# A change to a kernel

A Trainium2 kernel in raw Bass. Each change is traced through the code before it is run; then its result is given, and at the end why.

## The inputs

From the reference program:

~~~python
D_MODEL = 1024
BATCH = 1
SEQ = 512
DEPTH = 1
DEC_BATCH = 8
DEC_SEQ = 4
PAST_LEN = 4096
PAGE_SIZE = 128
W_MIX = 512
N_BRANCH = 4
RG_BLOCKS = 8
RG_BLOCK = W_MIX // RG_BLOCKS
RG_CONV = 4
RG_C = 8.0
CONF_CONV = 31
POOL_WINDOWS = (2, 4, 8, 16)
POOL_GROUPS = len(POOL_WINDOWS)
POOL_GW = W_MIX // POOL_GROUPS
POOL_BUF = max(POOL_WINDOWS) - 1
SC_CONV = 3
D_FF = -(-8 * D_MODEL // (3 * 256)) * 256
IN_COLS = 8 * W_MIX + N_BRANCH * D_MODEL
ALPHA = (2 * DEPTH) ** 0.25
BETA = (8 * DEPTH) ** -0.25
LN_EPS = 1e-5
kernel_name = "hybrid_rglru_conformer_pool_shortconv_decode_step"
~~~

The reference program's inputs, by name, type and shape:

~~~text
x_prompt: float32 [1, 512, 1024]
x_sample: float32 [8, 4, 1024]
state_rglru_h: float32 [1, 8, 512]
state_rglru_conv: float32 [1, 8, 3, 512]
state_conformer_conv: float32 [1, 8, 30, 512]
state_pool: float32 [1, 8, 15, 512]
state_shortconv: float32 [1, 8, 2, 512]
w_in: float32 [1, 1024, 8192]
rg_conv_w: float32 [1, 4, 512]
rg_conv_b: float32 [1, 512]
rg_w_a: float32 [1, 8, 64, 64]
rg_b_a: float32 [1, 512]
rg_w_x: float32 [1, 8, 64, 64]
rg_b_x: float32 [1, 512]
rg_lambda: float32 [1, 512]
cf_conv_w: float32 [1, 31, 512]
cf_conv_b: float32 [1, 512]
cf_ln_g: float32 [1, 512]
cf_ln_b: float32 [1, 512]
pool_w: float32 [1, 4, 128, 128]
pool_scale: float32 [1, 512]
sc_conv_w: float32 [1, 3, 512]
w_branch: float32 [1, 4, 512, 1024]
w_out: float32 [1, 1024, 1024]
ln1_g: float32 [1, 1024]
ln1_b: float32 [1, 1024]
w_ff_gate: float32 [1, 1024, 2816]
w_ff_up: float32 [1, 1024, 2816]
w_ff_down: float32 [1, 2816, 1024]
ln2_g: float32 [1, 1024]
ln2_b: float32 [1, 1024]
~~~

## The kernel

This version passes the check below. Parts that the changes do not touch are left out, as marked.

~~~python
from contextlib import ExitStack
import concourse.bass as bass
from concourse import mybir
F32 = mybir.dt.float32
F32R = mybir.dt.float32r
ALU = mybir.AluOpType
ACT = mybir.ActivationFunctionType
ds = bass.ds
P = 128
D = 1024
W = 512
SEQ = 512
B, T = 8, 4
NT = SEQ + B * T
HALF = NT // 2
FF = 2816
KD, KW, KF = D // P, W // P, FF // P
RING = 4
# ... lines 19 to 24 left out
BRANCH_ORDER = (3, 2, 0, 1)
U_MIX = KW * 8
# ... lines 27 to 42 left out
V_CFG, V_CFLB, V_PSC = V_CFB + 1, V_CFB + 2, V_CFB + 3
# ... lines 44 to 46 left out
class Chain:
    def __init__(self, eng, sem):
        self.eng, self.sem, self.base, self.local = eng, sem, 0, 0
        self.start = 0
    def link(self, ins):
        ins.then_inc(self.sem, 1)
        self.local += 1
        return self.base + self.local
    def after(self, value):
        self.eng.wait_ge(self.sem, value)
    def enter(self, i, per):
        self.start += self.local if isinstance(self.base, int) else 0
        self.base, self.local, self.per = i * per + self.start, 0, per
# ... lines 60 to 62 left out
        self.base, self.local = self.start, 0
    def flush(self):
        self.start += self.local
        self.base, self.local = self.start, 0
def build(nc, i_, o_):
    with ExitStack() as ctx:
        def sem(name):
            return ctx.enter_context(nc.semaphore(name))
        CH = NT * 4
        base = (nc.sbuf_base + 63) // 64 * 64
# ... lines 73 to 90 left out
        raw = [new(f"raw{s}", [P, 8, P], F32) for s in range(RING)]
        w_hi = [new(f"w_hi{s}", [P, 8, P], F32R) for s in range(RING)]
        w_lo = [new(f"w_lo{s}", [P, 8, P], F32R) for s in range(RING)]
# ... lines 94 to 104 left out
        bn = new("bn", [P, SEQ // P + 1, KD, 6], F32)
# ... lines 106 to 110 left out
        S = [at(f"scr{j}", [P, NT], F32, at_s + j * CH) for j in range(4)]
# ... lines 112 to 128 left out
        b_std = at("b_std", [P, NT], F32, at_v)
        b_mean = at("b_mean", [P, NT], F32, at_u + 4 * CH)
# ... lines 131 to 175 left out
        NTILE = SEQ // P
        at_k = at_r + (KF - KD) * CH
        r_tok = at("r_tok", [P, NTILE, D], F32, at_k)
        assert at_k + 4 * NTILE * D <= at_r + KF * CH
        at_t = at_r + 2 * KF * CH
        rs_tok = at("rs_tok", [B * T, D], F32, at_t)
# ... lines 182 to 202 left out
        def has(q, back):
            return not isinstance(q, int) or q >= back
# ... lines 205 to 236 left out
        main = ctx.enter_context(nc.psum_tensor("main", [P, 4, 512], F32))
        aux = ctx.enter_context(nc.psum_tensor("aux", [P, 4, 512], F32))
# ... lines 239 to 243 left out
        def aslot(s):
            return aux[:, 2 * s:2 * s + 2, 0:HALF]
# ... lines 246 to 248 left out
        SPLIT = SEQ // 2
# ... lines 250 to 255 left out
        def halves(ap):
            return ap.rearrange("p (h n) -> p h n", h=2)
# ... lines 258 to 275 left out
        w_hi_ready, w_lo_ready = sem("w_hi_ready"), sem("w_lo_ready")
# ... lines 277 to 284 left out
        dve = sem("dve_steps")
# ... lines 286 to 289 left out
        yc_split, yc_made = sem("yc_split"), sem("yc_made")
# ... lines 291 to 304 left out
        x_sum_ready, x_sum_hi_ready, x_sum_lo_ready = map(
            sem, ("x_sum_ready", "x_sum_hi_ready", "x_sum_lo_ready"))
# ... lines 307 to 317 left out
        g_made_ready, g_hi_ready, g_lo_ready, sums_back, b_read, b_summed = map(
            sem, ("g_made_ready", "g_hi_ready", "g_lo_ready", "sums_back", "b_read", "b_summed"))
# ... lines 320 to 327 left out
        gc11_ready, gc12_ready, gc22_ready = map(sem, ("gc11_ready", "gc12_ready", "gc22_ready"))
        rows_turned, rows_out = sem("rows_turned"), sem("rows_out")
        row_vecs, bn_zero = sem("row_vecs"), sem("bn_zero")
        bn_var, bn_std, bn_scale = sem("bn_var"), sem("bn_std"), sem("bn_scale")
        row_normed, rows_ready, pool_rows = sem("row_normed"), sem("rows_ready"), sem("pool_rows")
        last_done, last_out, vecs_copied = sem("last_done"), sem("last_out"), sem("vecs_copied")
        stored = sem("stored")
        w_in = i_["w_in"].rearrange("a (k p) n -> p (a k) n", p=P)
        w_br = i_["w_branch"].rearrange("a b (k p) n -> p (a b k) n", p=P)
        w_out = i_["w_out"].rearrange("a (k p) n -> p (a k) n", p=P)
# ... lines 338 to 342 left out
        o_x = o_["y_prompt"].rearrange("a (j p) d -> p (a j) d", p=P)
# ... lines 344 to 350 left out
        def _(sp):
            nc.disable_value_cache = True
            def unit(u, s, src):
                if not (isinstance(u, int) and u < RING):
                    sp.wait_ge(w_lo_ready, u - (RING - 1))
                sp.dma_start(raw[s][:, 0:src.shape[1], :], src).then_inc(raw_landed[s], 16)
            def in_col(idx, c):
                return w_in[:, :, ds(IN_ORDER[idx] * W + c * P, P)]
            sp.dma_start(xs_tok[:, :], x_s).then_inc(x_landed[4], 16)
            for j in range(SEQ // P):
                sp.dma_start(x_tok[:, j, :], x_p[:, j, :]).then_inc(x_landed[j], 16)
                if j < 2:
                    half = slice(j * (KD // 2), (j + 1) * (KD // 2))
                    sp.dma_start(raw[0][:, half, :], in_col(0, 0)[:, half, :])\
# ... lines 365 to 387 left out
            for dst, src in small:
                sp.dma_start(dst, src).then_inc(small_landed, 16)
            unit(RING - 1, RING - 1, in_col(RING - 1, 0))
            sp.wait_ge(sm_zeroed, 1)
            for k0, name in ((0, "rg_w_a"), (KW, "rg_w_x")):
                w = i_[name].rearrange("a (c two) i j -> (a two) i c j", two=2)
                for two in range(2):
                    q = slice(64 * two, 64 * two + 64)
                    sp.dma_start(sm_raw[q, k0:k0 + KW, q], w[two]).then_inc(sm_landed, 16)
# ... lines 397 to 410 left out
            def spill(j, part):
                ready, src = ((g_hi_ready, g_made_hi), (g_lo_ready, g_made_lo))[part]
                sp.wait_ge(ready, j + 1)
                sp.dma_start(kept_sums[2 * j + part], src[j][:, :, :].bitcast(F32)).then_inc(spilled[j], 16)
            def bring_back(j, part):
                if part == 0:
                    sp.wait_ge(unit_done, U_MIX + 16)
                elif j < 2:
                    sp.wait_ge(side_done, 3 * KW)
                elif j == 2:
                    sp.wait_ge(bnorm_ready, KW)
                else:
                    sp.wait_ge(ya_ready, KW)
                sp.wait_ge(spilled[j], 2 * 16)
                sp.dma_start((g_sum_hi, g_sum_lo)[part][j][:, :, :].bitcast(F32), kept_sums[2 * j + part])\
                  .then_inc(sums_back, 16)
            for k in range(32):
                q, i, mm = k // 16, k % 16 // 4, k % 4 // 2
                cols = (gate_cols, branch_cols)[k % 2](BRANCH_ORDER[q], i, mm)
# ... lines 430 to 447 left out
            for g in range(GATE_QUADS):
                q, i, u = 2 + g // 4, g % 4, U_QUAD + 4 * g
                n = BRANCH_ORDER[q]
                for mm in range(2):
                    if g and mm == 0:
                        sp.wait_ge(gt4_ready, g)
# ... lines 454 to 458 left out
            sp.wait_ge(h_copied, 1)
            sp.dma_start(rows2(o_["prompt_h"]), h_rows[0:1, :]).then_inc(stored, 16)
            sp.dma_start(rows2(o_["sample_h"]), h_rows[1:1 + B, :]).then_inc(stored, 16)
            sp.wait_ge(gt4_ready, GATE_QUADS)
# ... lines 463 to 469 left out
            for q in range(2):
                sp.wait_ge(w_lo_ready, U_FF + 2 * q + 2)
                for j, w in enumerate((w_g, w_u)):
                    sp.dma_start(raw[2 * q + j][:, :, :], w[:, :, (q + 2) * P:(q + 3) * P])\
                      .then_inc(raw_landed[2 * q + j], 16)
            with sp.Fori(1, QUADS // 2) as i:
                for p in range(2):
                    sp.wait_ge(right_lo_ready, i * 2 + (p - 1))
                    for j, w in enumerate((w_g, w_u)):
                        sp.dma_start(raw[2 * p + j][:, :, :], w[:, :, ds(i * (2 * P) + (p + 2) * P, P)])\
                          .then_inc(raw_landed[2 * p + j], 16)
            for m in range(KD):
                k = 0
                for part, n in enumerate(DOWN_SPLIT):
                    j = 3 * m + part
                    if j < RING:
                        sp.wait_ge(right_lo_ready, QUADS - 1 + j // 2)
                    if j == 2 * RING:
                        sp.wait_ge(stored, 2 * 16)
                        sp.wait_ge(p4_done, QUADS)
                        for dst, name in ((g_row, "ln2_g"), (b_row, "ln2_b")):
                            sp.dma_start(dst[:, :], i_[name].to_broadcast([P, D])).then_inc(row_vecs, 16)
                    unit(U_DOWN + j, j % RING, w_d[:, k:k + n, m * P:m * P + P])
                    k += n
            for rdy, cnt, dst, src in (
                    (rows_ready, 1, o_s, rs_tok[:, :]), (rows_ready, 2, o_x[:, 2, 0:D // 2], r_tok[:, 2, 0:D // 2]),
# ... lines 496 to 506 stand in the diff
        def _(pool):
            pool.memset(ident[:, :], 0.0).then_inc(consts, 1)
            pool.wait_ge(consts, 1)
            pool.affine_select(out=ident[:, :], in_=ident[:, :], compare_op=ALU.not_equal, fill=1.0,
                               base=0, pattern=[[-1, P]], channel_multiplier=1).then_inc(ident_ready, 1)
# ... lines 512 to 524 left out
            def lo(u, s, n):
                pool.wait_ge(w_hi_ready, u + 1)
                pool.tensor_tensor(w_lo[s][:, 0:n, :], raw[s][:, 0:n, :], w_hi[s][:, 0:n, :].bitcast(F32),
                                   ALU.subtract).then_inc(w_lo_ready, 1)
            first = slice(0, KD // 2)
            pool.wait_ge(first_hi_ready, 1)
            pool.tensor_tensor(w_lo[0][:, first, :], raw[0][:, first, :], w_hi[0][:, first, :].bitcast(F32),
                               ALU.subtract).then_inc(first_lo_ready, 1)
            rest = slice(KD // 2, KD)
            pool.wait_ge(w_hi_ready, 1)
            pool.tensor_tensor(w_lo[0][:, rest, :], raw[0][:, rest, :], w_hi[0][:, rest, :].bitcast(F32),
                               ALU.subtract).then_inc(w_lo_ready, 1)
            pool.wait_ge(w_lo_ready, 2)
# ... lines 538 to 572 left out
            for c in range(KW):
                for j in range(8):
                    u = RING + 8 * c + j
                    lo(u, u % RING, 8 if u < U_MIX else (8, KW)[u % 2])
# ... lines 577 to 589 left out
            for u in range(RING):
                lo(U_MIX + RING + u, u, (8, KW)[u % 2])
            pool.wait_ge(bsq_ready, 1)
            after(link(pool.tensor_tensor(bsq[:, 0, :], bsq[:, 0, :], bsq[:, 1, :], ALU.add)))
            link(pool.tensor_tensor(bsq[:, 0, :], bsq[:, 0, :], bsq[:, 2, :], ALU.add))
            after(link(pool.tensor_tensor(bsq[:, 1, :], bconv[:, 0, :], bconv[:, 1, :], ALU.add)))
# ... lines 596 to 604 stand in the diff
                pool.tensor_tensor(dst[:, :, :], raw[s][:, :, :], src_hi[:, :, :].bitcast(F32),
                                   ALU.subtract).then_inc(w_lo_ready, 1)
            def x1_lo(h, k):
                cols = slice(h * HALF, (h + 1) * HALF)
                pool.wait_ge(x1_hi_ready, h * KD + k + 1)
                pool.tensor_tensor(x_lo[:, k, cols], merged[:, k, cols], x_hi[:, k, cols].bitcast(F32),
                                   ALU.subtract).then_inc(x1_lo_ready, 1)
            for u in range(RING):
                lo(U_OUT + u, u, 8)
            for m in range(RING):
                lo_to(U_OUT + RING + m, wx_lo[m], wx_hi[m], m)
            lo(U_FF, 0, 8)
            lo(U_FF + 1, 1, 8)
            for k in range(KD):
                x1_lo(0, k)
                if k % 4 == 3:
                    lo(U_FF + 2 + k // 4, 2 + k // 4, 8)
            for k in range(KD // 2):
                x1_lo(1, k)
            with pool.Fori(0, KD // 4) as i:
# ... lines 625 to 633 stand in the diff
        @block.scalar
        def _(act):
            def hi(u, s):
# ... lines 637 to 640 left out
                act.activation(w_hi[s][:, :, :], raw[s][:, :, :], ACT.Copy).then_inc(w_hi_ready, 1)
            def u_quot(u, s):
                return (u - s) * (16 // RING) + 16
            def in_tile(idx, c, ahead=True):
# ... lines 645 to 649 left out
                if kind == B_VAL:
                    act.wait_ge(glu_made, c + 1)
                    if ahead:
                        act.activation(halves(b_val[:, :]), ps, ACT.Copy).then_inc(out_sem, 1)
# ... lines 654 to 657 left out
                elif kind == B_GATE:
                    act.activation(halves(b_sig[:, :]), ps, ACT.Sigmoid).then_inc(out_sem, 1)
                elif kind == D_C:
                    act.activation(halves(d_c[:, :]), ps, ACT.Copy).then_inc(out_sem, 1)
                elif kind == D_B:
                    act.wait_ge(db_used, c + 1)
                    act.activation(halves(d_b[:, :]), ps, ACT.Copy).then_inc(out_sem, 1)
# ... lines 665 to 674 left out
                elif kind == A_GATE:
                    act.activation(halves(agate[:, c, :]), ps, ACT.Copy).then_inc(out_sem, 1)
# ... lines 677 to 682 left out
            act.activation(w_hi[0][:, 0:KD // 2, :], raw[0][:, 0:KD // 2, :], ACT.Copy).then_inc(first_hi_ready, 1)
# ... lines 684 to 688 left out
            act.wait_ge(w_hi_ready, 1)
# ... lines 690 to 709 left out
            def pack_tails(c):
                act.wait_ge(cin_used, c + 2)
                act.wait_ge(ax_used, c + 2)
                for (buf, w, n0, n1) in ((glu_pad, PAD_B, 0, 240), (cin_pad, PAD_C, 240, 360),
                                         (ax_pad, PAD_A, 360, 384), (dch_pad, PAD_D, 384, 400)):
                    ins = act.activation(steps(packed[:, n0:n1]), sa(buf, w, T, w), ACT.Copy)
                ins.then_inc(rows_packed, 1)
            def store_tails(c):
# ... lines 718 to 723 left out
                cols = ds(c * P, P)
                for dst, r0, r1, src in (
# ... lines 726 to 731 left out
                    act.dma_start(rows3(o_[dst])[r0:r1, cols], src).then_inc(tails_stored, 16)
# ... lines 733 to 741 left out
            def gate(u, s, mm):
                act.wait_ge(unit_done, u + 1)
                act.activation(halves(sig[mm][:, :]), slot(0), ACT.Sigmoid).then_inc(tile_out[0], 1)
# ... lines 745 to 748 left out
            def side(j):
                if j < KW:
                    act.wait_ge(side_done, j + 1)
                    act.activation(halves(pool_t[:, j, :]), aslot(j % 2), ACT.Copy,
                                   scale=miscT[:, j, V_PSC:V_PSC + 1]).then_inc(side_out, 1)
# ... lines 754 to 765 left out
            def g_high(j):
                act.wait_ge(g_made_ready, j + 1)
                act.activation(g_made_hi[j][:, :, :], g_made[j][:, :, :], ACT.Copy).then_inc(g_hi_ready, 1)
# ... lines 769 to 821 left out
            def pairs(q, i, tails=False, jobs=False, to_quads=False):
                u = i * 4 + (U_MIX + 16 * q)
                if to_quads:
# ... lines 825 to 827 left out
                    act.activation(halves(sig[1][:, :]), slot(0), ACT.Sigmoid).then_inc(tile_out[0], 1)
# ... lines 829 to 835 left out
                if tails:
                    pack_tails(KW - 1)
# ... lines 838 to 848 stand in the diff
                    act.wait_ge(bvar_ready, 1)
                    act.activation(b_std[:, :], b_std[:, :], ACT.Sqrt).then_inc(bstd_ready, 1)
# ... lines 851 to 859 left out
                if q == 0 and i == 0:
                    g_high(i)
# ... lines 862 to 866 left out
                if q == 0 and 0 < i < 3:
                    g_high(i)
# ... lines 869 to 872 left out
            act.wait_ge(tile_out[1], U_MIX // 2 + 2)
# ... lines 874 to 925 left out
            for m in range(KD):
                if m < RING:
                    act.wait_ge(raw_landed[m], ((U_OUT + RING) // RING) * 16 + 16)
                    act.wait_ge(unit_done, U_OUT)
                    act.activation(wx_hi[m][:, :, :], raw[m][:, :, :], ACT.Copy).then_inc(w_hi_ready, 1)
# ... lines 931 to 950 left out
            def left_high(q, p):
# ... lines 952 to 956 left out
                act.activation(w_hi[2 * p][:, :, :], raw[2 * p][:, :, :], ACT.Copy).then_inc(left_hi_ready, 1)
            def right_high(q, p):
                act.wait_ge(t3_ready, nth(q, 1))
                if has(q, 2):
                    act.wait_ge(p7_done, nth(q, -1))
                else:
                    act.wait_ge(unit_done, U_FF + 2 * q + 2)
                act.activation(w_hi[2 * p + 1][:, :, :], raw[2 * p + 1][:, :, :], ACT.Copy)\
                   .then_inc(right_hi_ready, 1)
# ... lines 966 to 983 left out
            def silu_2(q, p):
                act.wait_ge(p4_done, nth(q, 1))
                if has(q, 1):
# ... lines 987 to 997 left out
            def quad(q, p, before, after):
# ... lines 999 to 1002 left out
                right_high(after, 1 - p)
                if has(q, 1):
# ... lines 1005 to 1011 left out
            x_sum_high(1)
            act.wait_ge(unit_done, U_FF + 1)
# ... lines 1014 to 1021 stand in the diff
                quad(q, q % 2, q - 1, q + 1)
            with act.Fori(1, QUADS // 2 - 1) as i:
# ... lines 1024 to 1052 left out
            def rows(m):
                act.wait_ge(rows_turned, m + 1)
                act.activation(r_tok[:, :, m * P:m * P + P],
                               aux[:, m % 2, :].rearrange("p (j n) -> p j n", j=NTILE), ACT.Copy)
                act.activation(rs_tok[:, m * P:m * P + P], aux[0:B * T, 2 + m % 2, 0:P], ACT.Copy)\
                   .then_inc(rows_out, 1)
# ... lines 1059 to 1067 left out
            act.wait_ge(row_vecs, 32)
            act.wait_ge(tile_out[0], T_DOWN + KD // 2 + 1)
            act.activation(g_ps, g_row[:, :], ACT.Copy).then_inc(vecs_copied, 1)
            act.wait_ge(rows_out, KD - 1)
            act.activation(b_ps, b_row[:, :], ACT.Copy).then_inc(vecs_copied, 1)
            for n, (j0, j1, c0, c1) in enumerate(LAST):
                act.wait_ge(rows_turned, KD + n)
                ins = act.activation(r_tok[:, j0:j0 + 2, D - P:D],
                                     aux[:, 1 - n, 0:2 * P].rearrange("p (j n) -> p j n", j=2), ACT.Copy)
                if n == 0:
                    ins = act.activation(rs_tok[:, D - P:D], aux[0:B * T, 1, 2 * P:3 * P], ACT.Copy)
                ins.then_inc(rows_out, 1)
                act.wait_ge(bn_var, n + 1)
                act.activation(bn_rs[:, j0:j1, 0:1], bn_mv[:, j0:j1, 1:2], ACT.Sqrt, bias=EPS).then_inc(bn_std, 1)
                act.wait_ge(bn_scale, n + 1)
                for j, c in (((3, 0), (2, D // 2)), ((1, D // 2),))[n]:
                    t = r_tok[:, j, c:D]
                    act.activation(t, t, ACT.Identity, scale=bn_rs[:, j, 0:1], bias=bn_rs[:, j, 1:2])\
                       .then_inc(row_normed, 1)
        @block.tensor
        def _(pe):
            def passes(ps, pairs, last):
                n = len(pairs)
                for k, (wh, wl, xh, xl) in enumerate(pairs):
                    for j, (w, x) in enumerate(((wl, xh), (wh, xl), (wh, xh))):
# ... lines 1093 to 1096 left out
            def unit(u, s, xs, ps_slot, first=True, last=True, n0=0, ready=None):
                pe.wait_ge(w_lo_ready, u + 1)
                n = len(xs)
                for k, (xh, xl) in enumerate(xs):
                    if ready:
                        pe.wait_ge(ready, n0 + k + 1)
                    for j, (w, x) in enumerate(((w_lo, xh), (w_hi, xl), (w_hi, xh))):
# ... lines 1104 to 1130 left out
            def first_unit(h, chunks):
                bank, cols = ((main[:, 0, 0:SPLIT], slice(0, SPLIT)),
                              (main[:, 1, 0:NT - SPLIT], slice(SPLIT, NT)))[h]
                for k in chunks:
                    pe.wait_ge(x_lo_ready, 4 * h + k // 2 + 2)
                    pe.wait_ge(*((first_lo_ready, 1) if k < KD // 2 else (w_lo_ready, 1)))
# ... lines 1137 to 1193 left out
            def side(j):
# ... lines 1195 to 1206 left out
                if j == KW:
                    pe.wait_ge(b_read, 1)
                passes(aslot(j % 2), [(sm_hi[:, t, :], sm_lo[:, t, :], src[:, c, :], src[:, KW + c, :])],
                       True).then_inc(side_done, 1)
            def b_sums():
# ... lines 1212 to 1217 left out
                mm.then_inc(b_summed, 1)
# ... lines 1219 to 1238 left out
            def block_x(k0, h):
                cols = slice(h * HALF, (h + 1) * HALF)
# ... lines 1241 to 1247 left out
            def gate_quad(q, i, xs, branch_ready):
# ... lines 1249 to 1252 left out
                left, right = (w_hi[0], w_lo[0]), (w_hi[1], w_lo[1])
# ... lines 1254 to 1258 left out
                pe.wait_ge(w_lo_ready, u + 1)
                pe.wait_ge(tile_out[0], t2_)
                multiply(bank_a, *left, 0, block_x(0, 0), first=True).then_inc(gp1_done, 1)
# ... lines 1262 to 1266 left out
                multiply(bank_b, *left, KH, block_x(KH, 0), first=True).then_inc(unit_done, 1)
                pe.wait_ge(w_lo_ready, u + 2)
# ... lines 1269 to 1302 left out
            def half_unit(hi_w, lo_w, xs, bank, h, ready=None, n0=0, first=True, last=True, k0=0):
                cols = slice(h * HALF, (h + 1) * HALF)
# ... lines 1305 to 1325 left out
            for h in range(2):
                for m in range(KD):
# ... lines 1328 to 1330 left out
                    if h == 0:
                        pe.wait_ge(w_lo_ready, U_OUT + m + 1)
# ... lines 1333 to 1350 left out
            for j in range(4):
                pe.wait_ge(w_lo_ready, U_FF + j + 1)
# ... lines 1353 to 1372 left out
            for j in range(2, 4):
                half_unit(w_hi[j], w_lo[j], x_in, ff_bank(j, 1), 1).then_inc(unit_done, 1)
# ... lines 1375 to 1380 left out
            def quad(q, p, before):
                bank_a, bank_b, bank_c = main[:, p, 0:HALF], aux[:, p, 0:HALF], main[:, 2 + p, 0:HALF]
                left, right = (w_hi[2 * p], w_lo[2 * p]), (w_hi[2 * p + 1], w_lo[2 * p + 1])
                sums_ = [(w_sum_hi[p][j], w_sum_lo[p][j]) for j in range(3)]
                pe.wait_ge(left_lo_ready, nth(q, 1))
                if has(q, 2):
# ... lines 1387 to 1389 left out
                multiply(bank_a, *left, 0, block_x(0, 1), first=True).then_inc(p1_done, 1)
                pe.wait_ge(t_lo_ready, nth(q, 1, 3))
                if has(q, 2):
                    pe.wait_ge(c12_ready, nth(q, -1))
                else:
                    pe.wait_ge(tile_out[1], T_FF + 2)
                    pe.wait_ge(x_sum_lo_ready, 1)
                multiply(bank_c, *sums_[0], 0, sum_x(0), first=True).then_inc(p5_done, 1)
                if has(q, 1):
# ... lines 1399 to 1401 left out
                if not has(q, 2):
                    pe.wait_ge(x_sum_lo_ready, 2)
                multiply(bank_a, *sums_[1], 0, sum_x(1)).then_inc(p6_done, 1)
                if has(q, 2):
                    pe.wait_ge(c11_ready, nth(q, -1))
                else:
                    pe.wait_ge(tile_out[q], T_FF + 3)
                multiply(bank_b, *left, KH, block_x(KH, 1), first=True).then_inc(p2_done, 1)
# ... lines 1410 to 1418 stand in the diff
            with pe.Fori(1, QUADS // 2 - 1) as i:
                for p in (1, 0):
                    quad((i, 2 - p), p, (i, 1 - p))
            quad(QUADS - 1, 1, QUADS - 2)
            def turn_rows(m):
                pe.wait_ge(r_ready, 2 * KD + m + 1)
                if m >= 2:
                    pe.wait_ge(rows_out, m - 1)
                r = S[m % 2]
                for j in range(NTILE):
                    pe.transpose(aux[:, m % 2, j * P:j * P + P], r[:, j * P:j * P + P], ident[:, :])
                pe.transpose(aux[0:B * T, 2 + m % 2, 0:P], r[:, SEQ:NT], ident[:, :]).then_inc(rows_turned, 1)
            pe.wait_ge(tile_out[1], T_DOWN + 1)
            for m in range(KD - 1):
# ... lines 1433 to 1439 left out
                for part, n in enumerate(DOWN_SPLIT):
# ... lines 1441 to 1449 left out
            def turn_last(n):
                c0, c1 = LAST[n][2:]
                pe.wait_ge(r_ready, 3 * KD + n)
                pe.wait_ge(rows_out, KD - 2 + n)
# ... lines 1454 to 1457 left out
                mm.then_inc(rows_turned, 1)
            pe.wait_ge(tile_out[1], T_DOWN + (KD - 1) // 2 + 1)
            for n, (j0, j1, c0, c1) in enumerate(LAST):
                k = 0
                for part, parts_ in enumerate(DOWN_SPLIT):
                    u = U_END - 3 + part
                    if n == 0:
                        pe.wait_ge(w_lo_ready, u + 1)
# ... lines 1466 to 1479 left out
        def _(ve):
            ch = Chain(ve, dve)
# ... lines 1482 to 1488 left out
            ve.tensor_copy(w_hi[0][:, KD // 2:KD, :], raw[0][:, KD // 2:KD, :]).then_inc(w_hi_ready, 1)
# ... lines 1490 to 1495 left out
            ve.wait_ge(w_hi_ready, 2)
            ve.wait_ge(w_lo_ready, 1)
            ve.tensor_tensor(w_lo[1][:, :, :], raw[1][:, :, :], w_hi[1][:, :, :].bitcast(F32), ALU.subtract)\
              .then_inc(w_lo_ready, 1)
# ... lines 1500 to 1628 left out
            def product(q, i, mm, quad=False):
                u = i * 4 + (U_MIX + 16 * q)
                ve.wait_ge(tile_out[0], i * 2 + ((U_MIX + 16 * q) // 2 + (1 - mm if quad else mm) + 2))
# ... lines 1632 to 1640 left out
                ve.wait_ge(tile_out[1], i * 2 + ((U_MIX + 16 * q) // 2 + (1 - mm if quad else mm) + 2))
# ... lines 1642 to 1671 left out
            def branch_low(c):
                s_b = S[2]
                ve.wait_ge(h_kept, c + 1)
                ve.wait_ge(ya_hi_ready, c + 1)
                ve.tensor_tensor(Y_A[:, c + KW, :], s_b[:, :], Y_A[:, c, :].bitcast(F32), ALU.subtract)\
# ... lines 1677 to 1688 stand in the diff
            ve.wait_ge(yc_made, KW)
            KH_ = KD // 2
            def x_part(k0, h):
                part = (slice(None), slice(k0, k0 + KH_), slice(h * HALF, (h + 1) * HALF))
                return x_hi[part].bitcast(F32), x_lo[part].bitcast(F32)
            def g_sum(j, n0=0, n1=3):
# ... lines 1695 to 1704 left out
                for n in range(n0, n1):
                    x, y_, op = steps_[n]
                    ins = ve.tensor_tensor(t, x, y_, op)
                    if n < 2:
                        after(link(ins))
                    else:
                        ins.then_inc(g_made_ready, 1)
# ... lines 1712 to 1714 left out
                                 ALU.subtract).then_inc(g_lo_ready, 1)
                ve.wait_ge(g_lo_ready, j + 1)
            def branch_norm(i):
# ... lines 1718 to 1732 stand in the diff
                                 ALU.subtract).then_inc(yc_split, 1)
            ve.wait_ge(yc_split, KW)
            statistics(W, b_mean, b_std, b_tmp, bvar_ready)
# ... lines 1736 to 1754 stand in the diff
            def gt_two(g, u):
                for s_ in range(2):
                    ve.wait_ge(raw_landed[s_], u * 4 + 16)
# ... lines 1758 to 1779 left out
            def w_low(u, s, n):
                ve.wait_ge(w_hi_ready, u + 1)
                ve.tensor_tensor(w_lo[s][:, 0:n, :], raw[s][:, 0:n, :], w_hi[s][:, 0:n, :].bitcast(F32),
                                 ALU.subtract).then_inc(w_lo_ready, 1)
            def gate_quad(q, i, last=False):
# ... lines 1785 to 1795 left out
                ve.wait_ge(tile_out[1], i * 2 + ((U_MIX + 16 * q) // 2 + 1))
# ... lines 1797 to 1814 left out
                if not last:
                    w_low(u + 6, 2, KW)
                product(q, i, 1, quad=True)
# ... lines 1818 to 1827 stand in the diff
                product(1, i, 0)
                recurrence(i)
                low(u + 4, 0, 8)
                low(u + 5, 1, KW)
                decay_start(i + 1)
                branch_low(i)
                product(1, i, 1)
                low(u + 6, 2, 8)
# ... lines 1836 to 1842 stand in the diff
            with ve.Fori(1, KD // 2 - 1) as i:
                ch.enter(i - 1, 2 + PER_REC)
                second_quarter(i)
            ch.leave(KD // 2 - 2)
# ... lines 1847 to 1862 left out
            ch.flush()
            with ve.Fori(0, 3) as i:
                ch.enter(i, 4)
                gate_quad(3, i)
            ch.leave(3)
            gate_quad(3, 3, last=True)
            ch.flush()
            def residual(m, u_done, t_val, n0, out):
                ve.wait_ge(unit_done, u_done)
                ve.scalar_tensor_tensor(halves(S[2][:, :]), halves(x_lo[:, m, :].bitcast(F32)), ALPHA,
# ... lines 1873 to 1877 left out
            def residual_half(h, m):
                step, cols = h * KD + m, slice(h * HALF, (h + 1) * HALF)
# ... lines 1880 to 1887 left out
                if 1 <= m < KD - 1:
                    if m == 1:
                        ve.wait_ge(rsq_ready, h * KD + 1)
                    if m == KD - 2:
                        if h == 1:
                            ve.wait_ge(stat_done, 1)
                        ve.tensor_tensor(acc_r[:, :], sum_r, merged[:, m, cols], ALU.add).then_inc(acc_ready, 1)
# ... lines 1895 to 1986 left out
            def right_low(q, p):
                s_ = 2 * p + 1
                ve.wait_ge(right_hi_ready, nth(q, 1))
                ve.tensor_tensor(w_lo[s_][:, :, :], raw[s_][:, :, :], w_hi[s_][:, :, :].bitcast(F32),
                                 ALU.subtract).then_inc(right_lo_ready, 1)
# ... lines 1992 to 2017 left out
            def quad(q, p, before, after_):
# ... lines 2019 to 2025 left out
                if has(q, 1):
# ... lines 2027 to 2029 left out
                right_low(after_, 1 - p)
# ... lines 2031 to 2033 left out
            def sum_x_low(j):
                ve.wait_ge(x_sum_hi_ready, j + 1)
                ve.tensor_tensor(x_sum_lo[:, j, :, :], x_sum[:, j, :, :], x_sum_hi[:, j, :, :].bitcast(F32),
                                 ALU.subtract).then_inc(x_sum_lo_ready, 1)
            last_sum(0, 0)
            ve.wait_ge(x1_lo_ready, KD + KD // 2)
            for k in range(KD // 2, KD):
                cols = slice(HALF, NT)
                ve.wait_ge(x1_hi_ready, KD + k + 1)
                ve.tensor_tensor(x_lo[:, k, cols], merged[:, k, cols], x_hi[:, k, cols].bitcast(F32),
# ... lines 2044 to 2051 left out
            ff_product(0, slot(1))
            left_low(0, 0)
            sum_x(3, a11, a21, ALU.subtract)
# ... lines 2055 to 2062 stand in the diff
            with ve.Fori(1, QUADS // 2 - 1) as i:
                for p in (1, 0):
                    o = 2 - p
# ... lines 2066 to 2089 left out
            def row_statistics(m):
                ve.wait_ge(rows_out, m + 1)
                for j in range(NTILE):
                    link(ve.bn_stats(bn[:, j, m, :], r_tok[:, j, m * P:m * P + P]))
                link(ve.bn_stats(bn[0:B * T, NTILE, m, :], rs_tok[:, m * P:m * P + P]))
            for m in range(KD - 1):
                if m >= 2:
                    ve.wait_ge(rows_turned, m - 1)
# ... lines 2098 to 2100 left out
            def residual_last(n):
# ... lines 2102 to 2104 left out
                ve.scalar_tensor_tensor(bank, x_lo[:, KD - 1, c0:c1].bitcast(F32), ALPHA, bank,
                                        ALU.mult, ALU.add).then_inc(last_out, 1)
                ve.wait_ge(last_out, n + 1)
# ... lines 2108 to 2117 stand in the diff
                    q = P if j < NTILE else B * T
                    ins = ve.bn_aggr(bn_mv[0:q, j, :], bn[0:q, j, :, :].rearrange("p k s -> p (k s)"))
                    if j < j1 - 1:
                        link(ins)
                ins.then_inc(bn_var, 1)
            def last_scale(h, j0, j1):
                ve.wait_ge(bn_std, h + 1)
                after(link(ve.reciprocal(bn_rs[:, j0:j1, 0:1], bn_rs[:, j0:j1, 0:1])))
                for j in ((2, 3), (1,))[h]:
                    ins = ve.tensor_scalar(bn_rs[:, j, 1:2], bn_mv[:, j, 0:1], bn_rs[:, j, 0:1], -1.0,
                                           ALU.mult, ALU.mult)
                ins.then_inc(bn_scale, 1)
                ve.wait_ge(bn_scale, h + 1)
            def weigh(t, q, j, cols):
                after(link(ve.scalar_tensor_tensor(t, t, bn_mv[0:q, j, 0:1], g_ps[0:q, cols],
                                                   ALU.subtract, ALU.mult)))
            def finish(t, q, j, cols):
                ve.scalar_tensor_tensor(t, t, bn_rs[0:q, j, 0:1], b_ps[0:q, cols], ALU.mult, ALU.add)\
                  .then_inc(rows_ready, 1)
            left = slice(0, D // 2)
            ve.wait_ge(rows_turned, KD - 2)
            row_statistics(KD - 2)
            residual_last(0)
            ve.wait_ge(bn_zero, 1)
# ... lines 2142 to 2147 stand in the diff
            residual_last(1)
# ... lines 2149 to 2161 stand in the diff
_INS = ["x_prompt", "x_sample", "state_rglru_h", "state_rglru_conv", "state_conformer_conv", "state_pool",
        "state_shortconv", "w_in", "rg_conv_w", "rg_conv_b", "rg_w_a", "rg_b_a", "rg_w_x", "rg_b_x",
        "rg_lambda", "cf_conv_w", "cf_conv_b", "cf_ln_g", "cf_ln_b", "pool_w", "pool_scale", "sc_conv_w",
        "w_branch", "w_out", "ln1_g", "ln1_b", "w_ff_gate", "w_ff_up", "w_ff_down", "ln2_g", "ln2_b"]
_OUTS = [("y_prompt", (1, SEQ, D)), ("y_sample", (B, T, D)),
         ("prompt_h", (1, 1, W)), ("prompt_rgc", (1, 1, 3, W)), ("prompt_cf", (1, 1, 30, W)),
         ("prompt_pool", (1, 1, 15, W)), ("prompt_sc", (1, 1, 2, W)),
         ("sample_h", (1, B, W)), ("sample_rgc", (1, B, 3, W)), ("sample_cf", (1, B, 30, W)),
         ("sample_pool", (1, B, 15, W)), ("sample_sc", (1, B, 2, W))]
def kernel(**inputs):
# ... lines 2172 to 2175 left out
    arrays, ins, outs = {}, {}, {}
    for name in _INS:
        a = _np.ascontiguousarray(inputs[name])
        arrays[f"in_{name}"] = a
        ins[name] = nc.dram_tensor(f"in_{name}", a.shape, mybir.dt.from_np(a.dtype), kind="ExternalInput").ap()
    for name, shape in _OUTS:
        outs[name] = nc.dram_tensor(f"out_{name}", shape, F32, kind="ExternalOutput").ap()
    build(nc, ins, outs)
    r = _run(nc, [arrays], core_ids=[0])
    return tuple(r.results[0][f"out_{name}"] for name, _ in _OUTS)
~~~

## The check

Each version is built for the chip and then run in the instruction-level simulator with its race detector on. The run must end, and the outputs must be finite and agree with the reference within bounds. A version can fail by a data race, a semaphore race, a deadlock, NaN or inf, wrong values, a read of memory that it has not written, or a refusal by the build. The simulator fills memory that was never written with NaN and refuses most reads of bytes that still belong to an earlier tile.

## Change 1, to the kernel above

~~~diff
--- before.py
+++ after.py
@@ -496,11 +496,13 @@
                     (pool_rows, 2, o_x[:, 3, :], r_tok[:, 3, :]),
                     (pool_rows, 4, o_x[:, 2, D // 2:D], r_tok[:, 2, D // 2:D]),
                     (rows_ready, 3, o_x[:, 0, :], r_tok[:, 0, :]),
-                    (pool_rows, 6, o_x[:, 1, D // 2:D], r_tok[:, 1, D // 2:D]),
-                    (rows_ready, 4, o_x[:, 1, 0:D // 2], r_tok[:, 1, 0:D // 2])):
+                    (pool_rows, 6, o_x[:, 1, D // 2:3 * D // 4], r_tok[:, 1, D // 2:3 * D // 4]),
+                    (rows_ready, 4, o_x[:, 1, 0:D // 4], r_tok[:, 1, 0:D // 4]),
+                    (rows_ready, 5, o_x[:, 1, D // 4:D // 2], r_tok[:, 1, D // 4:D // 2]),
+                    (pool_rows, 8, o_x[:, 1, 3 * D // 4:D], r_tok[:, 1, 3 * D // 4:D])):
                 sp.wait_ge(rdy, cnt)
                 sp.dma_start(dst, src).then_inc(stored, 16)
-            sp.wait_ge(stored, 16 * 9)
+            sp.wait_ge(stored, 16 * 11)
             sp.wait_ge(tails_stored, 1 + 9 * 16 * KW)
             nc.disable_value_cache = False
         @block.gpsimd
@@ -596,9 +598,6 @@
             link(pool.tensor_tensor(bsq[:, 0, :], bsq[:, 0, :], bsq[:, 3, :], ALU.add))
             after(link(pool.tensor_tensor(bsq[:, 1, :], bsq[:, 1, :], bconv[:, 2, :], ALU.add)))
             pool.tensor_tensor(bsq[:, 1, :], bsq[:, 1, :], bconv[:, 3, :], ALU.add).then_inc(bsq_summed, 1)
-            with pool.Fori(2, 16 // RING + 1) as i:
-                for u in range(RING):
-                    lo(i * RING + (U_MIX + u), u, (8, KW)[u % 2])
             pool.wait_ge(w_lo_ready, U_OUT)
             def lo_to(u, dst, src_hi, s):
                 pool.wait_ge(w_hi_ready, u + 1)
@@ -625,9 +624,10 @@
                 for j in range(12):
                     lo(i * 12 + (U_DOWN + j), j % RING, DOWN_SPLIT[j % 3])
             pool.wait_ge(row_vecs, 32)
-            for n, (j, cols) in enumerate(((3, slice(0, D)), (2, slice(D // 2, D)), (1, slice(D // 2, D)))):
+            for n, (j, cols) in enumerate(((3, slice(0, D)), (2, slice(D // 2, D)), (1, slice(D // 2, 3 * D // 4)),
+                                           (1, slice(3 * D // 4, D)))):
                 t = r_tok[:, j, cols]
-                pool.wait_ge(row_normed, n + 1)
+                pool.wait_ge(row_normed, min(n + 1, 3))
                 pool.tensor_tensor(t, t, g_row[:, cols], ALU.mult).then_inc(pool_rows, 1)
                 pool.wait_ge(pool_rows, 2 * n + 1)
                 pool.tensor_tensor(t, t, b_row[:, cols], ALU.add).then_inc(pool_rows, 1)
@@ -838,11 +838,17 @@
                 gate(u, 0, 0)
                 if jobs:
                     side(4 * (i - 1))
-                if q == 0 and i == 3:
-                    g_high(3)
+                if q == 0 and i == 2:
+                    act.wait_ge(b_summed, 1)
+                    act.wait_ge(yc_split, KW)
+                    for s_, dst in ((0, b_mean), (1, b_std)):
+                        ins = act.activation(halves(dst[:, :]), aslot(s_), ACT.Copy, scale=1.0 / W)
+                    ins.then_inc(b_read, 1)
                 used(u + 1, 1)
                 if jobs:
                     side(4 * (i - 1) + 1)
+                if q == 0 and i == 3:
+                    g_high(3)
                 if tails:
                     store_tails(KW - 1)
                 if q == 0 and i == 2:
@@ -1014,8 +1020,8 @@
             act.activation(halves(S[0][:, :]), slot(0), ACT.Silu).then_inc(tile_out[0], 1)
             left_high(0, 0)
             x_sum_high(2)
+            right_high(0, 0)
             x_sum_high(3)
-            right_high(0, 0)
             act.wait_ge(unit_done, U_FF + 3)
             act.activation(halves(S[1][:, :]), gate_f1, ACT.Silu).then_inc(tile_out[0], 1)
             for q in range(3):
@@ -1410,9 +1416,11 @@
                 pe.wait_ge(right_lo_ready, nth(q, 1))
                 pe.wait_ge(kept_5_ready, nth(q, 1))
                 if not has(q, 2):
-                    pe.wait_ge(x_sum_lo_ready, 4)
+                    pe.wait_ge(x_sum_lo_ready, 3)
                 multiply(bank_c, *right, KH, sum_x(2)).then_inc(p3_done, 1)
                 pe.wait_ge(kept_2_ready, nth(q, 1))
+                if not has(q, 2):
+                    pe.wait_ge(x_sum_lo_ready, 4)
                 multiply(bank_a, *right, 0, sum_x(3)).then_inc(p7_done, 1)
             for q in range(3):
                 quad(q, q % 2, q - 1)
@@ -1677,12 +1685,8 @@
                     .then_inc(ya_ready, 1)
                 ve.wait_ge(ya_ready, c + 1)
             def statistics(n, mean, var, prod2, sem_out):
-                ve.wait_ge(b_summed, 1)
-                link(ve.tensor_scalar(halves(mean[:, :]), aslot(0), 1.0 / n, None, ALU.mult))
-                after(ch.base + ch.local)
-                ve.tensor_scalar(halves(var[:, :]), aslot(1), 1.0 / n, None, ALU.mult).then_inc(b_read, 1)
+                ve.wait_ge(b_read, 1)
                 after(link(ve.tensor_tensor(prod2[:, :], mean[:, :], mean[:, :], ALU.mult)))
-                ve.wait_ge(b_read, 1)
                 after(link(ve.tensor_tensor(var[:, :], var[:, :], prod2[:, :], ALU.subtract)))
                 ve.tensor_scalar(var[:, :], var[:, :], 0.0, EPS, ALU.max, ALU.add).then_inc(sem_out, 1)
             ve.wait_ge(tails_taken, KW + 1)
@@ -1718,15 +1722,24 @@
                 t = bconv[:, i, :]
                 after(link(ve.tensor_tensor(t, t, b_mean[:, :], ALU.subtract)))
                 ve.tensor_tensor(t, t, b_std[:, :], ALU.mult).then_inc(bnorm_ready, 1)
+            def low(u, s, n):
+                ve.wait_ge(w_hi_ready, u + 1)
+                ve.tensor_tensor(w_lo[s][:, 0:n, :], raw[s][:, 0:n, :], w_hi[s][:, 0:n, :].bitcast(F32),
+                                 ALU.subtract).then_inc(w_lo_ready, 1)
             product(0, 0, 0)
             g_sum(0)
             product(0, 0, 1)
             softplus()
             g_low(0)
             product(0, 1, 0)
+            ve.wait_ge(w_lo_ready, U_MIX + 8)
+            low(U_MIX + 8, 0, 8)
+            low(U_MIX + 9, 1, KW)
             g_sum(1)
             product(0, 1, 1)
+            low(U_MIX + 10, 2, 8)
             g_low(1)
+            low(U_MIX + 11, 3, KW)
             for c in range(KW):
                 ve.wait_ge(yc_ready, c + 1)
                 ve.tensor_tensor(Y_C[:, c + KW, :], pool_t[:, c, :], Y_C[:, c, :].bitcast(F32),
@@ -1736,19 +1749,27 @@
             g_sum(2, 0, 1)
             ve.wait_ge(spilled[1], 2 * 16)
             product(0, 2, 0)
+            low(U_MIX + 12, 0, 8)
+            low(U_MIX + 13, 1, KW)
             g_sum(2, 1, 3)
             ve.wait_ge(bstd_ready, 1)
             after(link(ve.reciprocal(b_std[:, :], b_std[:, :])))
             g_low(2)
             product(0, 2, 1)
+            low(U_MIX + 14, 2, 8)
             branch_norm(0)
             branch_norm(1)
+            low(U_MIX + 15, 3, KW)
             g_sum(3)
             product(0, 3, 0)
+            low(U_MIX + 16, 0, 8)
+            low(U_MIX + 17, 1, KW)
             g_low(3)
             branch_norm(2)
             branch_norm(3)
             product(0, 3, 1)
+            low(U_MIX + 18, 2, 8)
+            low(U_MIX + 19, 3, KW)
             decay_start(0)
             gb11, gb21 = raw[0][:, 0:KH_, :], raw[0][:, KH_:KD, :]
             gb12, gb22 = raw[1][:, 0:KH_, :], raw[1][:, KH_:KD, :]
@@ -1818,10 +1839,6 @@
                 if not last:
                     gt_low(g + 1, 2)
                 product(q, i, 0, quad=True)
-            def low(u, s, n):
-                ve.wait_ge(w_hi_ready, u + 1)
-                ve.tensor_tensor(w_lo[s][:, 0:n, :], raw[s][:, 0:n, :], w_hi[s][:, 0:n, :].bitcast(F32),
-                                 ALU.subtract).then_inc(w_lo_ready, 1)
             def second_quarter(i):
                 u = i * 4 + (U_MIX + 16)
                 decay_and_input(i)
@@ -1836,7 +1853,6 @@
                 low(u + 7, 3, KW)
             ve.wait_ge(gelu_ready, 1)
             ve.wait_ge(sqrt_ready, 1)
-            ve.wait_ge(w_lo_ready, U_MIX + 20)
             second_quarter(0)
             ch.flush()
             ve.wait_ge(sqrt_ready, 2)
@@ -2055,8 +2071,8 @@
             sum_low(0, 0, 2)
             sum_x_low(1)
             sum_x_low(2)
+            right_low(0, 0)
             sum_x_low(3)
-            right_low(0, 0)
             ff_product(1, up_f1)
             for q in range(3):
                 quad(q, q % 2, q - 1, q + 1)
@@ -2108,10 +2124,10 @@
                 ve.scalar_tensor_tensor(S[1][:, c0:c1], x_hi[:, KD - 1, c0:c1].bitcast(F32), ALPHA, bank,
                                         ALU.mult, ALU.add).then_inc(r_ready, 1)
             def last_statistics(h, j0, j1):
-                ve.wait_ge(rows_out, KD + h)
+                ve.wait_ge(rows_turned, KD + h)
                 for j in range(j0, j1):
                     q = P if j < NTILE else B * T
-                    t = r_tok[:, j, D - P:D] if j < NTILE else rs_tok[:, D - P:D]
+                    t = aux[0:q, 1 - h, (j - j0) * P:(j - j0 + 1) * P]
                     link(ve.bn_stats(bn[0:q, j, KD - 1, :], t))
                 after(ch.base + ch.local)
                 for j in range(j0, j1):
@@ -2142,6 +2158,7 @@
             last_statistics(0, 2, NTILE + 1)
             last_scale(0, 2, NTILE + 1)
             ve.wait_ge(vecs_copied, 2)
+            ve.wait_ge(rows_out, KD)
             weigh(rs_tok[:, :], B * T, NTILE, slice(0, D))
             finish(rs_tok[:, :], B * T, NTILE, slice(0, D))
             weigh(r_tok[:, 2, left], P, 2, left)
@@ -2149,13 +2166,15 @@
             finish(r_tok[:, 2, left], P, 2, left)
             last_statistics(1, 0, 2)
             ve.wait_ge(bn_var, 2)
+            ve.wait_ge(rows_out, KD + 1)
             weigh(r_tok[:, 0, left], P, 0, left)
             last_scale(1, 0, 2)
             right = slice(D // 2, D)
             weigh(r_tok[:, 0, right], P, 0, right)
             finish(r_tok[:, 0, :], P, 0, slice(0, D))
             weigh(r_tok[:, 1, left], P, 1, left)
-            finish(r_tok[:, 1, left], P, 1, left)
+            for cols in (slice(0, D // 4), slice(D // 4, D // 2)):
+                finish(r_tok[:, 1, cols], P, 1, cols)
 N_SMALL = 21
 PER_REC = 8
 PER_B = 4
~~~

### Trace

1. Hunks, in order.
- SP stores: row tile 1 goes out in four quarters (pool_rows 6 and 8, rows_ready 4 and 5); the final stored count goes 9 to 11.
- Pool: the Fori computing w_lo for units U_MIX+8 to U_MIX+19 is removed.
- Pool tail: four (j, cols) pieces of r_tok instead of three; the row_normed wait is capped at 3.
- ACT pairs(): g_high(3) moves later; at q=0, i=2 ACT now copies aslot(0) and aslot(1) to b_mean and b_std and increments b_read.
- ACT: right_high(0,0) moves before x_sum_high(3).
- PE quad: the x_sum_lo_ready wait becomes 3, then 4 before sum_x(3).
- DVE statistics(): the two PSUM reads are removed; it waits for b_read.
- DVE: low() is defined earlier and called for U_MIX+8 to U_MIX+19; the wait for U_MIX+20 is removed.
- DVE: right_low(0,0) moves before sum_x_low(3).
- DVE last_statistics: reads aux instead of r_tok and waits for rows_turned; rows_out waits are added before weigh; the last finish is split in two.

2. Do the stores count correctly? The earlier total was 9: two h stores and seven row stores. Two entries are added, giving 11. pool_rows per piece is 2, 4, 6, 8. rows_ready: rs_tok 1, tile 2 left 2, tile 0 3, tile 1 quarters 4 and 5. Each wait names the increment that completes its bytes. Closed.

3. Pool tail. row_normed increments are three: (3, all), (2, right), (1, right). Piece n=3 uses columns 768:1024 of tile 1, inside the third ACT write, and waits for 3. The wait `pool_rows, 2 * n + 1` gives 1, 3, 5, 7, matching the increments. Closed.

4. Split weights. Removed loop: i = 2, 3, 4 with u = 0..3 gives U_MIX+8 to U_MIX+19, twelve units. New calls: 8, 9, 10, 11, 12, 13, 14, 15, 16, 17, 18, 19, with slots u%4 and sizes 8 and KW alternating. Same coverage. Could DVE increments mix with Pool's? DVE first waits for `w_lo_ready, U_MIX + 8`, Pool's last lo being U_MIX+7, and Pool then waits for U_OUT. Each low waits for w_hi_ready of its unit. The hi lines inside pairs() are not printed; the pattern matches second_quarter, where low(u+4) and low(u+5) follow product(.., 0) and low(u+6) and low(u+7) follow product(.., 1). The dropped wait for U_MIX+20 guarded Pool's work; DVE is now the producer, and second_quarter(0) continues at U_MIX+20. No fault found in the printed lines.

5. b_read. DVE statistics() now begins with `ve.wait_ge(b_read, 1)`; the sole visible increment is on ACT's second copy. That copy waits for b_summed and for yc_split = KW. yc_split comes from DVE after low(U_MIX+11), before statistics. ACT's sequence in pairs(0, 2) is
 gate(U_MIX+8), `if jobs: side(4 * (i - 1))`, then the new copy.
With i=2 the job is side(4).

6. Can side(4) finish before b_read? PE's side has `if j == KW: pe.wait_ge(b_read, 1)` with KW = 512//128 = 4, so PE holds side(4)'s matmuls, and its side_done increment 5, until b_read is 1. That wait exists because aslot(0) and aslot(1) hold the b sums. ACT's side(4) is taken here to consume PE's result in aslot(0). For j<KW it shows `act.wait_ge(side_done, j + 1)`; the j>=KW arm is left out.

7. Is jobs set at q=0, i=2? The call lines are left out. `if j < KW` and `j % 2` need a concrete j, and bring_back waits for `side_done, 3 * KW` = 12 sides; four per i gives i = 1, 2, 3. Sides 0..3 write pool_t[:, 0..3], which DVE reads for Y_C after product(0, 1, 1) and before product(0, 2, 0). They therefore belong to pairs(0, 1), and sides 4..7 to pairs(0, 2). The DVE recurrence needs gates by the second quarter, which agrees.

8. The cycle, traced. ACT at pairs(0, 2) issues gate(U_MIX+8), then side(4), and stops for side_done 5. PE at side(4) stops on b_read >= 1. b_read's increment stands behind side(4) in ACT's in-order stream. DVE stops in statistics() on b_read. Before the change DVE made b_read without needing ACT past pairs(0, 1), so ACT could stand in side(4) while DVE released it. Now no engine can move.

9. Is another b_read source available? statistics() lost both its increments; the semaphore's name appears elsewhere only in its declaration and waits. Nothing printed breaks the cycle.

10. Feed-forward reorder. ACT does x_sum_high(2), right_high(0,0), x_sum_high(3); DVE does sum_x_low(2), right_low(0,0), sum_x_low(3). The orders agree. PE waits for 3 before sum_x(2) and 4 before sum_x(3), in quads 0 and 1 where has(q,2) is false. Closed.

11. Last statistics. Bank 1-h: h=0 reads columns 0:384 for j=2,3,4, the last with 32 partitions, matching ACT's 2P:3P source for rs_tok. h=1 reads bank 0, columns 0:256. Addresses are right and bn_stats has one PSUM input. Yet ACT reads the same bank after the same `rows_turned, KD + n`, with nothing ordering the two engines. The Trainium skill's PSUM page says ScalarE and VectorE reads of one bank and quadrant at once collide, reads against reads included. Whether the simulator reports it is not shown; it is a possible second fault, much later in the run.

12. The later weigh writes to rs_tok and r_tok follow rows_out waits KD and KD+1, so they do not overtake ACT's copies.

13. Ranking: the ACT/PE/DVE cycle at pairs(0, 2) is met first and holds on every schedule, provided jobs covers i=2 as step 7 derives. The shared-bank read at the tail would only be reached afterwards. The forecast is a hang.

Verdict before the run: it deadlocks (chance of passing: 12 in 100).

### Result

The version failed with a data race.

~~~text
PsumBankConflict: PSUM bank conflict (core 0): Activation READ(aux) and the earlier DVE READ(aux) both use PSUM bank 5, partitions 0-31, and nothing orders them: the earlier instruction is DVE instruction #1039 and engine Activation is only synchronized with DVE instructions through #1036.
Prior Instruction I-9109 : DVE BNStats out=[dt.float32@bn_71_set+234:[[240, 32], [1, 6]]] in=[dt.float32@aux_set+768:[[2048, 32], [1, 128]]]  update:S[dve_steps]++1
Current Instruction I-2346 : ACT Activation wait:S[rows_turned]>=8 out=[dt.float32@r_tok_156_set+2944:[[4096, 128], [1024, 2], [1, 128]]] in=[dt.float32@aux_set+512:[[2048, 128], [1, 256]], 0, 1, 0] func=ActivationFunctionType.Copy 
~~~

## Trying a fix

Step 11 found this fault: DVE's bn_stats (#1039, aux offset 768, 32 partitions) and ACT's copy (offset 512, `rows_turned` 8) both read bank 5, with ACT synchronized only through #1036. The copy must follow `bn_var`; ACT then needs `rows_out` before normalizing `r_tok`.

~~~diff
--- before.py
+++ after.py
@@ -1079,4 +1079,5 @@
             for n, (j0, j1, c0, c1) in enumerate(LAST):
                 act.wait_ge(rows_turned, KD + n)
+                act.wait_ge(bn_var, n + 1)
                 ins = act.activation(r_tok[:, j0:j0 + 2, D - P:D],
                                      aux[:, 1 - n, 0:2 * P].rearrange("p (j n) -> p j n", j=2), ACT.Copy)
@@ -1084,5 +1085,5 @@
                     ins = act.activation(rs_tok[:, D - P:D], aux[0:B * T, 1, 2 * P:3 * P], ACT.Copy)
                 ins.then_inc(rows_out, 1)
-                act.wait_ge(bn_var, n + 1)
+                act.wait_ge(rows_out, KD + n)
                 act.activation(bn_rs[:, j0:j1, 0:1], bn_mv[:, j0:j1, 1:2], ACT.Sqrt, bias=EPS).then_inc(bn_std, 1)
                 act.wait_ge(bn_scale, n + 1)
~~~

`bn_var` rises after the `bn_stats` reads, so both ACT copies now follow DVE on their bank. No cycle appears: the statistics wait for `rows_turned`, not for the copies. The `rows_out` wait restores an order that `bn_scale` no longer carries to the `r_tok` normalization. Counts stay unchanged. The remaining risk is an undisclosed PSUM use in the left-out tail lines, or a later fault in the split stores; a pass is likely. Chance of passing: 86 in 100.

The patched version passed the check.

The pass confirms that ordering ACT's copies after `bn_var` cures the conflict; the patched version was not run on a chip. It orders more than needed: the last `bn_stats` would suffice, so the overlap with `bn_aggr` goes. Nor is "an order that `bn_scale` no longer carries" true: Sqrt follows the copies in ACT's queue, and `bn_std` leads to `bn_scale`. The `rows_out` wait, untested alone, only repeats that order.

## Why change 1 failed

The Trainium skill's PSUM page decides the case: two engines on one bank and quadrant need an order, even if both only read. Before the change DVE read SBUF after ACT's copies, held by `ve.wait_ge(rows_out, KD + h)`. A run on a chip would be harmed if the reads overlap in time: the page gives `PSUM_COLLISION`, status 1004 and readers that mostly get wrong data (not run).

The trace in hindsight. Step 8 went wrong, on a premise in step 6 about lines that are not printed. Step 7 took `jobs` to be set at q = 0, i = 2, from "four per i" and `side_done, 3 * KW`, though the calls of `pairs` are not printed. Step 8 made a certain hang of it. Step 9's "lost both its increments" is false of `b_read`: `statistics` had one such increment, and the `link` that was also removed counts `dve_steps`. The run reached the tail, so ACT was not held there.

Step 11 had the real pair, bank and missing order, then set it aside with "Whether the simulator reports it is not shown". The check runs with the race detector on, and two unordered reads that the skill page calls a collision were a plain candidate for it. Step 13 ranked an inference about unseen calls above a fault visible in print.

To carry over. When a read moves from an SBUF copy back to its PSUM source, list every other engine that may use the same bank and quadrant at that time, whichever semaphore releases it, and look for an order between them, even if all of them only read.
